# A change to a kernel

A Trainium2 kernel in raw Bass. Each change is traced through the code before it is run; then its result is given, and at the end why.

## The inputs

From the reference program:

~~~python
D_MODEL = 1024
BATCH = 1
SEQ = 1024
DEPTH = 1
D_MIX = 2 * D_MODEL
SSD_INNER = D_MIX // 2
SSD_HEAD_DIM = 64
SSD_HEADS = SSD_INNER // SSD_HEAD_DIM
SSD_GROUPS = 2
SSD_HEADS_PER_GROUP = SSD_HEADS // SSD_GROUPS
SSD_STATE = 128
CONV_WIDTH = 4
CONV_DIM = SSD_INNER + 2 * SSD_GROUPS * SSD_STATE
CHUNK = 128
POOL_WINDOWS = (2, 4, 8, 16)
POOL_WIDTH = D_MIX - SSD_INNER
POOL_GROUP_DIM = POOL_WIDTH // len(POOL_WINDOWS)
IN_PROJ_DIM = SSD_INNER + CONV_DIM + SSD_HEADS + POOL_WIDTH
MEM_LEN = 256
XATTN_HEADS = 4
XATTN_HEAD_DIM = D_MODEL // XATTN_HEADS
D_FF = int(math.ceil((8 * D_MODEL / 3) / 256) * 256)
EPS = 1e-6
DEPTH_2 = 2
GRID_W = 64
Q_BLOCK = 128
HEAD_DIM = 64
ROPE_THETA = 10000.0
A_HEADS = 8
A_KV_HEADS = 2
A_GROUPS = A_HEADS // A_KV_HEADS
A_Q = A_HEADS * HEAD_DIM
A_KV = A_KV_HEADS * HEAD_DIM
A_OUT = A_Q
B_HEADS = 8
B_NOPE = 64
B_ROPE = 32
B_V = 64
B_Q_LORA = 256
B_KV_LORA = 128
B_OUT = B_HEADS * B_V
C_HEADS = 16
C_KV_HEADS = 4
WINDOW = 128
def setup_inputs(seed=0):
    out = dict(first_inputs(seed))
    for name, value in second_inputs(seed + 1).items():
        if name != "x":
            out[name + "_2"] = value
    return out
def setup_inputs(seed=0):
    import zlib
    import numpy as np
    out = dict(_drawn_inputs(seed))
    spreads = {}
    factors = {'mix_norm': 2.966,
     'conv_b': 3.408,
     'd_skip': 8.0,
     'ssd_norm': 5.334,
     'pool_scale': 5.722,
     'xattn_norm': 8.0,
     'mem_norm': 8.0,
     'ffn_norm': 5.015,
     'final_norm': 2.715,
     'norm_w_2': 8.0,
     'ada_b_2': 4.521,
     'a_q_norm_2': 8.0,
     'a_k_norm_2': 8.0,
     'b_q_lora_norm_2': 8.0,
     'b_kv_lora_norm_2': 8.0,
     'b_w_uq_2': 3.525,
     'b_w_uk_2': 3.68,
     'c_sink_2': 8.0,
     'final_norm_2': 2.834}
    for name, (base, spread) in spreads.items():
        noise = np.random.default_rng([zlib.crc32(name.encode()), seed]).standard_normal(out[name].shape)
        drawn = base * np.exp(spread * noise) if base else spread * noise
        out[name] = __import__('jax').numpy.asarray(drawn.astype(out[name].dtype))
    for name, factor in factors.items():
        out[name] = (out[name] * factor).astype(out[name].dtype)
    return out
~~~

## The kernel

This version passes the check below. Parts that the changes do not touch are left out, as marked.

~~~python
import numpy as np
import concourse.bass as bass
from concourse import mybir
from concourse.alu_op_type import AluOpType as ALU
ACT = mybir.ActivationFunctionType
F32 = mybir.dt.float32
F32R = mybir.dt.float32r
AX = mybir.AxisListType.X
S = 1024
D = 1024
EPS = 1e-6
FF = 2816
# ... lines 13 to 23 left out
    def up(self, key=None):
        self.n += self.by
        if key is not None:
            assert self.table.get(key, self.n) == self.n, key
            self.table[key] = self.n
        return self.sem, self.by
    def to(self, key):
        return self.sem, self.table.get(key, 1) if self.sem is None else self.table[key]
    def here(self):
        return self.sem, self.n
class Paper:
    def wait_ge(self, sem, value):
        return self
    def then_inc(self, sem, by):
        return self
# ... lines 39 to 54 left out
        self.w_hi, self.w_lo, self.mm, self.hi, self.lo = m["w_hi"], m["w_lo"], m["mm"], m["hi"], m["lo"]
# ... lines 56 to 68 left out
    at = 0
# ... lines 70 to 77 left out
def const_layout():
    at = 0
    for name, n in (("ident", 128), ("ones", 128), ("causal", 128), ("rot", 128), ("heads", 128),
                    ("inv", 16), ("eps", 1), ("hmask", 4)):
# ... lines 82 to 86 left out
class Kernel:
    def __init__(self, dr, sb, ps):
        self.dr, self.sb, self.P, self.T = dr, sb, ps, sb["T"]
        self.H, self.XH, self.XL = sb["H"], sb["XH"], sb["XL"]
        self.AH, self.AL = sb["AH"], sb["AL"]
        self.order, self.no, self.end, self.count, self.tiles, self.ring = [], {}, {}, {}, {}, 0
# ... lines 93 to 104 left out
    def slabs(self, stage, aps, width=128, pairs=(0, 1, 2), whole=False):
        j = 0
        for n, ap in enumerate(aps):
# ... lines 108 to 110 left out
            for c0 in range(0, cols, cols if whole else width):
                self.ring += 1
                self.tiles[stage, j] = (pairs[self.ring % len(pairs)], min(width, cols - c0))
                self.end[i] = (stage, j)
# ... lines 115 to 117 left out
    def slab(self, name, ap, end):
        self.no[name] = len(self.order)
        self.end[len(self.order)] = end
# ... lines 121 to 194 left out
    def act_weights(self, e, i):
        if i < len(self.order):
            m = self.order[i].shape[1] * self.order[i].shape[2]
            e.wait_ge(*self.s.w[i % 2].to(i))
            if i > 1:
                e.wait_ge(*self.s.mm.to(self.end[i - 2]))
# ... lines 201 to 389 left out
    def dve_diagonal(self, e, name, v, diag, m):
        d = diag[:, 0:128 * m].rearrange("p (c l) -> p c l", l=128)
        e.wait_ge(*self.s.dve.here())
        e.tensor_tensor(d, self.con("ident").unsqueeze(1).to_broadcast([128, m, 128]),
                        v.unsqueeze(2).to_broadcast([128, m, 128]), ALU.mult).then_inc(*self.s.dve.up((name, "diag")))
# ... lines 395 to 429 left out
    def dve_half_diagonal(self, e, name, diag, h, eps=EPS):
# ... lines 431 to 443 left out
        e.tensor_tensor(diag[:, self.half_of(h)].rearrange("p (c l) -> p c l", l=128),
                        self.con("ident").unsqueeze(1).to_broadcast([128, 4, 128]),
                        v.unsqueeze(2).to_broadcast([128, 4, 128]), ALU.mult).then_inc(*self.s.dve.up((name, "diag", h)))
# ... lines 447 to 554 left out
        sb = self.sb
# ... lines 556 to 574 left out
        sb = self.sb
# ... lines 576 to 608 left out
    def dve_pool(self, e):
        sb = self.sb
# ... lines 611 to 617 left out
        def v(g):
            w = 2 << g
            VP, SA, SB = sb["pool_t"]
            def empty(e, j):
# ... lines 622 to 634 left out
                e.tensor_tensor(dst[:, 16:15 + w], src[:, 16:15 + w], self.con("inv")[:, 0:w - 1],
# ... lines 636 to 694 left out
    def act_conv(self, e):
        sb = self.sb
# ... lines 697 to 701 left out
        def end(e, n):
# ... lines 703 to 710 left out
        def empty(e, n):
# ... lines 712 to 716 left out
            if n:
                end(e, n - 1)
# ... lines 719 to 723 left out
        end(e, 11)
# ... lines 725 to 736 left out
        sb = self.sb
# ... lines 738 to 790 left out
    def dve_mem_norm(self, e):
# ... lines 792 to 794 left out
        e.tensor_tensor(ME, ME, self.sb["MR"][:, :].unsqueeze(1).to_broadcast([128, 8, 256]),
                        ALU.mult).then_inc(*self.s.dve.up("mem"))
    def act_softplus(self, e):
# ... lines 798 to 801 left out
        e.activation(q1, q1, ACT.Exp, scale=-1.0).then_inc(*self.s.act.up("exp"))
        e.wait_ge(*self.s.dve.to("one+"))
        e.activation(q3, q2, ACT.Ln).then_inc(*self.s.act.up("ln"))
    def dve_softplus(self, e):
# ... lines 806 to 810 left out
        e.wait_ge(*self.s.act.to("exp"))
# ... lines 812 to 862 left out
    def dve_dt_diagonals(self, e):
        dd = self.sb["dtq"][3][:, 0:128].rearrange("h (c g) -> h c g", c=8)
        e.wait_ge(*self.s.act.to("dec"))
        e.tensor_tensor(dd, self.sb["CD"][:, :].unsqueeze(2).to_broadcast([16, 8, 16]),
                        self.sb["consts"][0:16, 0:16].unsqueeze(1).to_broadcast([16, 8, 16]),
# ... lines 868 to 880 left out
    def act_dt_tokens(self, e):
        p3 = self.P[3]
        e.wait_ge(*self.s.mm.to("tokens"))
        e.activation(self.sb["TOK"][:, 0:256], p3[:, 0:256], ACT.Copy).then_inc(*self.s.act.up())
        e.activation(self.sb["TOK"][:, 256:384], p3[:, 512:640], ACT.Copy).then_inc(*self.s.act.up())
# ... lines 886 to 892 left out
    def tok(self, i, c):
        t = self.sb["TOK"][:, :].rearrange("p (i c h) -> p i c h", i=3, c=8)
        return t[:, i, c, :].unsqueeze(2).to_broadcast([128, 16, 64])
# ... lines 896 to 922 left out
        sb, s = self.sb, self.s
        pt, pb, pm, py = self.P
# ... lines 925 to 987 left out
        sb, s = self.sb, self.s
# ... lines 989 to 1000 left out
    def act_decay(self, e, n):
# ... lines 1002 to 1009 left out
        for g in range(2):
            x = RM[:, 8 * g:8 * g + 8, :]
            e.activation(x, x, ACT.Exp, scale=-1.0).then_inc(*self.s.act.up(("exp", n, g)))
    def pool_ssd(self, e):
        sb, s = self.sb, self.s
        a = VECS["d_skip"][0]
        skip = sb["vecs"][:, a:a + 8].unsqueeze(2).to_broadcast([128, 8, 128])
# ... lines 1017 to 1023 left out
        for n in range(8):
            if 1 < n:
                cd = sb["CDB"][:, :].rearrange("p (c h) -> p c h", c=7)[:, n - 1, :].unsqueeze(2)
                e.wait_ge(*s.dve.to(("st", n - 2)))
                e.tensor_tensor(self.hd(sb["STM"][:, :]), self.hd(sb["ST"][:, :]), cd.to_broadcast([128, 16, 64]),
# ... lines 1029 to 1042 left out
    def dve_ssd(self, e):
        sb, s = self.sb, self.s
        pt, pb, pm, py = self.P
        XS, ST = sb["XS"], sb["ST"][:, :]
        def weigh(n, g):
            x = self.rows_of(n)[:, 8 * g:8 * g + 8, :]
            cb = pb[:, 768 + 128 * g:896 + 128 * g].unsqueeze(1).to_broadcast([128, 8, 128])
            e.wait_ge(*s.act.to(("exp", n, g)))
# ... lines 1051 to 1061 left out
        for c in range(-1, 8):
            n, YT = c + 1, self.T[2 + c % 2]
            if n < 8:
# ... lines 1065 to 1073 left out
                e.tensor_tensor(pb[:, 768:1024].rearrange("p (g l) -> p g l", g=2),
                                pb[:, 512:768].rearrange("p (g l) -> p g l", g=2),
                                self.con("causal").unsqueeze(1).to_broadcast([128, 2, 128]),
# ... lines 1077 to 1163 left out
        sb, s = self.sb, self.s
# ... lines 1165 to 1196 left out
        sb, s = self.sb, self.s
# ... lines 1198 to 1239 left out
        sb, s = self.sb, self.s
# ... lines 1241 to 1276 left out
        sb, s, P = self.sb, self.s, self.P
# ... lines 1278 to 1336 left out
    def act_xattn(self, e):
        sb, s = self.sb, self.s
        for n in range(20):
# ... lines 1340 to 1345 left out
            if 1 <= n < 17:
                w = sb["WST"][(n - 1) % 4]
# ... lines 1348 to 1369 left out
    def dve_xattn(self, e):
        sb, s = self.sb, self.s
        for n in range(20):
            if 2 <= n < 18:
                self.dve_scale_two(e, sb["xP"][(n - 2) % 3], sb["WST"][(n - 2) % 4], ("xsc", n - 2),
# ... lines 1375 to 1378 left out
            if n < 16:
                e.wait_ge(*s.mm.to(("xs", n)))
                e.tensor_reduce(sb["WST"][n % 4][:, 0:2], self.x_scores(n), AX, ALU.max,
# ... lines 1382 to 1434 left out
    def dve_ada(self, e, n):
# ... lines 1436 to 1438 left out
        if k == 0:
            e.wait_ge(*(self.s.mm.to(("ada", n // 8 - 1)) if n else self.s.act.to("sc")))
# ... lines 1441 to 1482 left out
        s, sb = self.s, self.sb
# ... lines 1484 to 1501 left out
    def act_ffn(self, e):
        s, T, a = self.s, self.T, VECS["c_2"][0]
        e.activation(self.sb["SC"][:, :], self.sb["vecs"][:, a:a + 8], ACT.Silu).then_inc(*s.act.up("sc"))
# ... lines 1505 to 1532 left out
    def dve_ffn(self, e):
        s, T, sb = self.s, self.T, self.sb
# ... lines 1535 to 1589 left out
        e.memset(self.sb["WST"][1][:, 0:1], EPS * EPS).then_inc(*s.dve.up())
# ... lines 1591 to 1594 left out
    def both_weights(self):
        return self.sb["WST"][0][:, 0:8]
# ... lines 1597 to 1607 left out
    def act_two_norms(self, e):
# ... lines 1609 to 1615 left out
        eps2 = self.sb["WST"][1][:, 0:1]
# ... lines 1617 to 1634 left out
        def add(j, h=0):
# ... lines 1636 to 1739 left out
        n, gain, at, _, _ = self.latent(name)
# ... lines 1741 to 1752 left out
        n, _, at, hi, _ = self.latent(name)
# ... lines 1754 to 1764 left out
        n, _, at, hi, lo = self.latent(name)
# ... lines 1766 to 1787 left out
        before = "va" if name == ("ka",) else ((("qa", name[1] - 1) if name[1] else ("ka",)), 1)
# ... lines 1789 to 1809 left out
    def act_rotary_halves(self, e, name):
        x = self.T[0]
        e.wait_ge(*self.s.dve.to((name, "end")))
# ... lines 1813 to 1822 left out
    def dve_rotary_end(self, e, name):
# ... lines 1824 to 1843 left out
        e.tensor_tensor(x, x, y, ALU.mult).then_inc(*s.dve.up((name, "end")))
# ... lines 1845 to 1899 left out
            self.act_latent(e, "lq", j)
            if j:
                self.act_first_norm(e)
                self.act_latent_squares(e, "lq")
        def keys_latent(e, j):
            self.act_latent(e, "ck", j)
            self.act_latent_end(e, "lq")
        self.act_tiles(e, "lq", queries_latent)
        self.act_tiles(e, "va", lambda e, j: (value(e, j), self.act_latent_root(e, "lq")))
        self.act_tiles(e, "ck", keys_latent)
        for stage in EVEN:
            task = self.BEHIND.get(stage)
            if stage[0] == "g":
                empty = lambda e, j, stage=stage: gate(e, stage[1])
            elif stage[0] == "kr":
                empty = rope_key
            else:
                empty = lambda e, j, stage=stage: self.act_rotary(e, stage)
            if task == "va":
                behind = self.act_turn_values
            elif task == "ck roots":
                behind = lambda e: self.act_latent_root(e, "ck")
            elif task == "ck":
                behind = lambda e: self.act_latent_end(e, "ck")
            else:
                behind = task and (lambda e, task=task: self.act_rotary_end(e, task))
                if task:
                    empty = lambda e, j, own=empty, task=task: (own(e, j), self.act_rotary_halves(e, task))
            self.act_tiles(e, stage, empty, behind and {0: behind})
    def act_latent_root(self, e, name):
        self.act_roots(e, name, self.P[3][:, 0:8], 0, 128 * self.latent(name)[0], self.s.mm.to((name, "roots")))
    def dve_latent_root(self, e, name):
        v = self.dve_roots(e, name, 8, 0, 128 * self.latent(name)[0])
        self.dve_diagonal(e, name, v, self.T[2], 8)
    def dve_even(self, e):
        def queries_latent(e, j):
            if j:
                self.dve_square(e, "lq", j)
                self.dve_first_norm(e)
        self.dve_tiles(e, "lq", queries_latent)
        self.dve_tiles(e, "va", lambda e, j: None, {0: lambda e: self.dve_latent_root(e, "lq")})
        self.dve_tiles(e, "ck", lambda e, j: None, {0: lambda e: self.dve_latent_end(e, "lq")})
        for stage in EVEN:
            task = self.BEHIND.get(stage)
            if task == "va":
                behind = self.dve_turn_values
            elif task == "ck roots":
                behind = lambda e: self.dve_latent_root(e, "ck")
            elif task == "ck":
                behind = lambda e: self.dve_latent_end(e, "ck")
            else:
                behind = task and (lambda e, task=task: self.dve_rotary_end(e, task))
            self.dve_tiles(e, stage, lambda e, j: None, behind and {0: behind})
    def beside(self, n):
        h, i = n // 8, n % 8
        plain = {1: ("k", 0), 3: ("k", 1), 5: ("q", 0), 7: ("q", 1)}
        if h < 7:
            return {5: ("cos",), 9: ("sin",), 13: ("sum",), 17: ("key rope", 0), 25: ("rope", 0, 0, 0),
                    27: ("rope", 0, 0, 1), 29: ("rope", 0, 1, 0), 31: ("rope", 0, 1, 1), 33: ("rope end", 0),
                    35: ("v", 0, 0), 37: ("v", 0, 1), 39: ("v", 0, 2), 41: ("v", 0, 3)}.get(n)
        if h == 16:
            return {2: ("gate", 0), 3: ("gate", 1), 4: ("gate", 2), 5: ("gate", 3)}.get(i)
        nxt = h - 7
        out = {1: {1: ("q", 0), 3: ("q", 1), 5: ("k", 0), 6: ("key rope", 1), 7: ("k", 1)},
               2: {1: ("k", 0), 2: ("v", 1, 0), 3: ("k", 1), 4: ("v", 1, 1), 5: ("q", 0), 6: ("v", 1, 2), 7: ("q", 1)},
               3: {1: ("k", 0), 2: ("v", 1, 3), 3: ("k", 1), 5: ("q", 0), 7: ("q", 1)},
               4: {0: ("rope", 1, 0, 0), 1: ("rope", 1, 0, 1), 2: ("rope", 1, 1, 0), 3: ("rope", 1, 1, 1),
                   4: ("rope end", 1), 5: ("k", 0), 6: ("k", 1), 7: ("q", 0)},
               5: {0: ("q", 1, 4), 1: ("k", 0), 3: ("k", 1), 5: ("q", 0), 7: ("q", 1)},
               8: {}}.get(nxt, plain).get(i)
        if out and out[0] in ("q", "k"):
            return out[0], (out[2] if len(out) > 2 else nxt), out[1]
        return out
    def operands(self, n):
        sb, h = self.sb, n // 8 % 8
        if n < 64:
            kv = h // 4
            return [(sb["QS"][h], sb["KH2"][kv]), (sb["QS"][h], sb["KL2"][kv])], sb["VA"][:, :, kv, :]
        (qh, ql), (kh, kl) = sb["QB"][h % 2], sb["KB"][h % 2]
        return [(qh, kh), (ql, kh), (qh, kl)], sb["VB"][h // 4][:, :, h % 4, :]
# ... lines 1980 to 1987 stand in the diff
        return (n - 7) // 2 % 2
    def px(self, n):
        return self.T[n % 3]
    def turned(self, d):
        return self.P[2][:, 512 * d:512 * d + 512].rearrange("p (k q) -> p k q", k=4)
    def probs(self, name, n, d):
        return self.sb[name][n // 2 % 2][:, 4 * d:4 * d + 4, 128 * (n % 2):128 * (n % 2) + 128]
    def head_ready(self, n):
        s, h, i = self.s, n // 8 - 8, n % 8
        if n < 64 or i not in (0, 4):
            return []
        if i == 4:
            return [(s.lo, ("q", h, 1))]
        return [(s.q[h % 2][0], h), (s.q[h % 2][1], h), (s.lo, ("key rope", h % 2)), (s.lo, ("k", h, 1)), (s.lo, ("q", h, 0))]
    def pe_attention(self, e):
        s = self.s
        free = [[*self.emptied[3]], [*self.emptied[3]]]
        def wait(tokens):
            for count, key in tokens:
                e.wait_ge(*count.to(key))
        def turned(n):
            for d in range(2):
                if n:
                    e.wait_ge(*s.lo.to(("pt", n - 1, d)))
                elif d == 0:
                    self.pe_place(e, 2)
                e.wait_ge(*s.pool.to(("sc", n)))
                for k in range(4):
                    c = 512 * d + 128 * k
                    ins = self.turn(e, self.P[2][:, c:c + 128], self.px(n)[:, c:c + 128])
                ins.then_inc(*s.mm.up(("t", n, d)))
        def scores(n):
            passes, i, p = self.operands(n)[0], n % 8, self.P[n % 2]
            if n > 1:
                e.wait_ge(*s.act.to(("exp", n - 2)))
            else:
                self.pe_place(e, n)
            wait(self.head_ready(n))
            qs = slice(128 * i, 128 * i + 128)
            for k in range(2):
                ks = slice(512 * k, 512 * k + 512)
                for m, (a, c) in enumerate(passes):
                    ins = e.matmul(p[:, ks], a[:, qs], c[:, ks], start=m == 0, stop=m == len(passes) - 1)
            ins.then_inc(*s.mm.up(("s", n)))
        def values(n, part):
            u, v = n // 2 % 2, self.operands(n)[1]
            PH, PL, o = self.sb["PTH"][u], self.sb["PTL"][u], self.pv(u)[:, 0:256]
            if part == 0:
                wait(free[u])
                e.wait_ge(*s.lo.to(("pt", n, 1)))
                if n % 8 == 1 and n > 64:
                    e.wait_ge(*s.lo.to(("v", (n - 64) // 32, 3)))
            for k in range(4 * part, 4 * part + 4):
                if k:
                    e.matmul(o[0:64, :], v[:, k, 0:64], PL[:, k, :], start=False, stop=False, skip_group_check=True)
                ins = e.matmul(o, v[:, k, :], PH[:, k, :], start=k == 0, stop=k == 7, skip_group_check=True)
                if k == 0:
# ... lines 2045 to 2051 stand in the diff
            return [w[:, 0] for w in self.halves(i)]
        def beside(n, job):
            u, kind = self.bank(n), job[0]
            o = self.pv(u)
            if kind in ("rope", "v", "q", "k"):
                wait(free[u])
            if kind == "rope":
                g, j, t = job[1:]
                wh, wl = slab("rv", g)
                ts = slice(512 * t, 512 * t + 512)
                for k in range(2):
                    c = slice(256 * k + 128 * j, 256 * k + 128 * j + 128)
                    ins = self.three(e, o, wh[:, c], wl[:, c], self.sb["CQH"][:, k, ts], self.sb["CQL"][:, k, ts],
                                     k == 0, k == 1)
                ins.then_inc(*s.mm.up(("bank", "r", g, j, t)))
                free[u] = [(s.dve, job)]
            elif kind == "v":
                g, part = job[1:]
                wh, wl = slab("rv", g)
                for k in range(2):
                    ts = slice(256 * part + 128 * k, 256 * part + 128 * k + 128)
                    ins = self.three(e, o[:, 256 * k:256 * k + 256], self.sb["CKH"][:, 0, ts], self.sb["CKL"][:, 0, ts],
                                     wh[:, 512:768], wl[:, 512:768], True, True)
                ins.then_inc(*s.mm.up(("bank", "v", g, part)))
                free[u] = [(s.lo, job)]
            elif kind == "q":
                h, t = job[1:]
                wh, wl = slab("qk", h // 4)
                ts = slice(512 * t, 512 * t + 512)
                for k in range(2):
                    c = slice(256 * k + 64 * (h % 4), 256 * k + 64 * (h % 4) + 64)
                    ins = self.three(e, o[0:64, :], wh[:, c], wl[:, c], self.sb["CQH"][:, k, ts],
                                     self.sb["CQL"][:, k, ts], k == 0, k == 1)
                ins.then_inc(*s.mm.up(("bank", "q", h, t)))
                free[u] = [(s.lo, job)]
            elif kind == "k":
                h, t = job[1:]
                wh, wl = slab("qk", h // 4)
                c, ts = slice(512 + 64 * (h % 4), 576 + 64 * (h % 4)), slice(512 * t, 512 * t + 512)
                ins = self.three(e, o[0:64, :], wh[:, c], wl[:, c], self.sb["CKH"][:, 0, ts], self.sb["CKL"][:, 0, ts],
                                 True, True)
                ins.then_inc(*s.mm.up(("bank", "k", h, t)))
                free[u] = [(s.lo, job)]
        e.wait_ge(*s.lo.to((("qa", 3), 1)))
        e.wait_ge(*s.dve.to(("kl", 1)))
        for n in range(134):
            if 0 <= n - 3 < 128:
                turned(n - 3)
            if n < 128:
                scores(n)
            job = self.beside(n)
            if job:
                beside(n, job)
            at, part = (n - 4, 0) if n % 2 else (n - 5, 1)
# ... lines 2106 to 2112 stand in the diff
        s, sb = self.s, self.sb
        scale_b = float(np.float32(96.0) ** np.float32(-0.5))
        y6, y7, rp = sb["O"][:, 6, :], sb["O"][:, 7, :], slice(64, 96)
        def beside(n, job):
            u, kind = self.bank(n), job[0]
            o = self.pv(u)
            if kind == "sum":
                e.wait_ge(*s.dve.to("keys"))
                e.activation(y6[rp, :], y6[0:32, :], ACT.Copy).then_inc(*s.act.up("keys"))
            elif kind == "key rope":
                c = job[1]
                e.wait_ge(*s.act.to("keys"))
                if c:
                    e.wait_ge(*s.mm.to(("pv", 31)))
                e.activation(sb["KB"][c][0][rp, :], y6[rp, :], ACT.Copy).then_inc(*s.hi.up(job))
            elif kind == "rope end":
                e.wait_ge(*s.dve.to(("queries", job[1])))
                e.activation(sb["RQH"][:, :], self.T[3], ACT.Copy).then_inc(*s.hi.up(job))
            elif kind == "v":
                g, part = job[1:]
                src = o.rearrange("p (k h d) -> p k h d", k=2, h=4)
                e.wait_ge(*s.mm.to(("bank", "v", g, part)))
                e.activation(sb["VB"][g][:, 2 * part:2 * part + 2, :, 0:64], src, ACT.Copy).then_inc(*s.hi.up(job))
            elif kind == "q":
                h, t = job[1:]
                e.wait_ge(*s.mm.to(("bank", "q", h, t)))
                e.activation(sb["QB"][h % 2][0][0:64, 512 * t:512 * t + 512], o[0:64, :], ACT.Copy,
                             scale=scale_b).then_inc(*s.hi.up(job))
            elif kind == "k":
                h, t = job[1:]
                e.wait_ge(*s.mm.to(("bank", "k", h, t)))
                e.activation(sb["KB"][h % 2][0][0:64, 512 * t:512 * t + 512], o[0:64, :],
                             ACT.Copy).then_inc(*s.hi.up(job))
            elif kind == "gate":
                j = job[1]
                e.wait_ge(*s.gl[j].to("back"))
                e.activation(sb["GA"][:, j, :], sb["GA"][:, j, :], ACT.Silu).then_inc(*s.act.up(("gate", j)))
        e.wait_ge(*s.lo.to((("qa", 3), 1)))
        e.activation(y7[0:64, :], sb["KR"][:, :], ACT.Copy).then_inc(*s.act.up("y7"))
        for n in range(134):
            at = n - 3
            if 0 <= at < 128:
                for d in range(2):
                    e.wait_ge(*s.mm.to(("t", at, d)))
                    if at > 3:
                        e.wait_ge(*s.mm.to(("pv", at // 2 - 2)))
                    e.activation(self.probs("PTH", at, d), self.turned(d), ACT.Copy).then_inc(*s.hi.up(("pt", at, d)))
            at = n - 1
            if 0 <= at < 128:
                w = sb["WST"][at % 4]
                e.wait_ge(*s.dve.to(("max", at)))
                if at > 2:
                    e.wait_ge(*s.mm.to(("t", at - 3, 1)))
                e.activation(self.px(at), self.P[at % 2], ACT.Exp, bias=w[:, 0:1],
                             accum_out=w[:, 1:2]).then_inc(*s.act.up(("exp", at)))
            job = self.beside(n)
            if job:
                beside(n, job)
            for i, position in self.WEIGHTS.items():
                if position == n:
# ... lines 2173 to 2183 stand in the diff
        scale_b = float(np.float32(96.0) ** np.float32(-0.5))
        y6, y7, rp = sb["O"][:, 6, :], sb["O"][:, 7, :], slice(64, 96)
        def beside(n, job):
            u, kind = self.bank(n), job[0]
            o = self.pv(u)
            if kind == "cos":
                e.wait_ge(*s.rt.to("in"))
                e.tensor_tensor(y6[0:32, :], y7[0:32, :], KRT[0:32, 0, :], ALU.mult).then_inc(*s.dve.up())
            elif kind == "sin":
                e.tensor_tensor(y7[0:32, :], y7[32:64, :], KRT[32:64, 1, :], ALU.mult).then_inc(*s.dve.up("sin"))
            elif kind == "sum":
                e.wait_ge(*s.dve.to("sin"))
                e.tensor_tensor(y6[0:32, :], y6[0:32, :], y7[0:32, :], ALU.add).then_inc(*s.dve.up("keys"))
            elif kind == "key rope":
                kh, kl = sb["KB"][job[1]]
                self.dve_low(e, job, kl[rp, :], y6[rp, :], kh[rp, :])
            elif kind == "rope":
                g, j, t = job[1:]
                ts = slice(512 * t, 512 * t + 512)
                if g == 0 and j + t == 0:
                    e.wait_ge(*s.g[7].to("even"))
                elif j + t == 0:
                    e.wait_ge(*s.lo.to(("rope end", 0)))
                    e.wait_ge(*s.q[1][0].to(3))
                    e.wait_ge(*s.q[1][1].to(3))
                e.wait_ge(*s.mm.to(("bank", "r", g, j, t)))
                e.scalar_tensor_tensor(out=(self.T[3], y7)[j][:, ts], in0=o, scalar=scale_b, in1=KRT[:, j, ts],
                                       op0=ALU.mult, op1=ALU.mult).then_inc(*s.dve.up(job))
            elif kind == "rope end":
                x = self.T[3]
                e.wait_ge(*s.dve.to(("rope", job[1], 1, 1)))
                e.tensor_tensor(x, x, y7, ALU.add).then_inc(*s.dve.up(("queries", job[1])))
                self.dve_low(e, job, sb["RQL"][:, :], x, sb["RQH"][:, :])
            elif kind == "v":
                g, part = job[1:]
                self.dve_low(e, job, sb["VB"][g][:, 2 * part:2 * part + 2, :, 64:128],
                             o.rearrange("p (k h d) -> p k h d", k=2, h=4),
                             sb["VB"][g][:, 2 * part:2 * part + 2, :, 0:64])
            elif kind == "q":
                h, t = job[1:]
                ts = slice(512 * t, 512 * t + 512)
                qh, ql = sb["QB"][h % 2]
                e.wait_ge(*s.hi.to(job))
                e.scalar_tensor_tensor(out=ql[0:64, ts], in0=o[0:64, :], scalar=scale_b,
                                       in1=qh[0:64, ts].bitcast(F32), op0=ALU.mult,
                                       op1=ALU.subtract).then_inc(*s.lo.up(job))
                if (h, t) == (7, 0):
                    e.wait_ge(*s.q[1][0].to(7))
                    e.wait_ge(*s.q[1][1].to(7))
            elif kind == "k":
                h, t = job[1:]
                ts = slice(512 * t, 512 * t + 512)
                kh, kl = sb["KB"][h % 2]
                self.dve_low(e, job, kl[0:64, ts], o[0:64, :], kh[0:64, ts])
            elif kind == "gate":
                self.dve_gate(e, job[1])
        for n in range(134):
            at = n - 2
            if 0 <= at < 128:
                w = sb["WST"][at % 4]
                e.wait_ge(*s.act.to(("exp", at)))
                if at > 3:
                    e.wait_ge(*s.pool.to(("sc", at - 4)))
                e.reciprocal(w[:, 2:3], w[:, 1:2]).then_inc(*s.dve.up(("inv", at)))
            at = n - 3
            if 0 <= at < 128:
                for d in range(2):
                    self.dve_low(e, ("pt", at, d), self.probs("PTL", at, d), self.turned(d), self.probs("PTH", at, d))
            if n < 128:
                e.wait_ge(*s.mm.to(("s", n)))
                e.tensor_reduce(sb["WST"][n % 4][:, 0:1], self.P[n % 2], AX, ALU.max,
                                negate=True).then_inc(*s.dve.up(("max", n)))
            job = self.beside(n)
            if job:
                beside(n, job)
# ... lines 2259 to 2279 stand in the diff
        e.wait_ge(*s.act.to("y7"))
        e.dma_start(self.sb["KRT"][:, :, :], self.dr["rope_b"]).then_inc(*s.rt.up("in"))
        self.sp_weights(e, self.no["qk", 1] + 1)
        for h in range(8):
            r = 32 * (h % 4)
            e.wait_ge(*s.lo.to(("rope end", h // 4)))
            e.wait_ge(*s.mm.to(self.pair_free(h)))
            for n, name in enumerate(("RQH", "RQL")):
                e.dma_start(self.sb["QB"][h % 2][n][64:96, :].bitcast(F32),
                            self.sb[name][r:r + 32, :].bitcast(F32)).then_inc(*s.q[h % 2][n].up(h))
            if h == 0:
                self.sp_weights(e, self.no["eo", 0] + 1)
            elif h == 3:
                self.sp_weights(e, self.no["eo", 1] + 1)
            elif h == 5:
                e.wait_ge(*s.mm.to(("pv", 47)))
                for j in range(4):
                    e.dma_start(self.sb["GA"][:, j, :], self.dr["gT"][:, j, :]).then_inc(*s.gl[j].up("back"))
        e.wait_ge(*s.mm.to(("bank", "q", 7, 1)))
        self.sp_reload(e, "back2")
    def sp_even_out(self, e):
        e.wait_ge(*self.s.mm.to(("s", 127)))
        for j in range(4, 8):
            e.dma_start(self.sb["GA"][:, j, :], self.dr["gT"][:, j, :]).then_inc(*self.s.gl[j].up("back"))
        self.sp_weights(e, self.no["vo", 0] + 3)
    def pe_even_out(self, e):
        s = self.s
        self.pe_linear(e, "eo", self.AH, self.AL, lambda k: [(s.lo, ("eo", k))], lambda j: [(s.dve, ("h5", j))],
                       paired=True, upto=7)
        self.pe_last_by_halves(e, "eo", self.AH, self.AL, lambda j: [(s.dve, ("h5", j))], {
            2: lambda e: self.pe_half_roots(e, "n5", self.T[2], 0),
            5: lambda e: self.pe_half_spread(e, "n5", self.T[2], 0)})
    def act_even_out(self, e):
        s, GA = self.s, self.sb["GA"]
        for j in range(8):
            if 3 <= j < 7:
                e.wait_ge(*s.gl[j + 1].to("back"))
                e.activation(GA[:, j + 1, :], GA[:, j + 1, :], ACT.Silu).then_inc(*s.act.up(("gate", j + 1)))
            e.wait_ge(*s.dve.to(("gate", j)))
            e.activation(self.AH[:, j, :], self.sb["O"][:, j, :], ACT.Copy).then_inc(*s.hi.up(("eo", j)))
        def empty(e, j):
            e.wait_ge(*s.dve.to(("h5", j)))
            self.act_square(e, "n5", j, self.H[:, j, :])
        self.act_tiles(e, "eo", empty, upto=7)
        self.act_half_square(e, "n5", "h5", 0)
        self.act_half_root(e, "n5", 0)
        self.act_half_shifted(e, "x5", 1, 0, 0)
        self.act_half_shifted(e, "x5", 1, 0, 1)
        self.act_weights(e, self.no["eo", 7] + 2)
        self.act_half_square(e, "n5", "h5", 1)
        self.act_half_shifted(e, "x5", 1, 0, 2)
        self.act_half_root(e, "n5", 1)
        for k in range(3, 8):
            self.act_half_shifted(e, "x5", 1, 0, k)
        for k in range(8):
            self.act_half_shifted(e, "x5", 1, 1, k)
    def act_half_square(self, e, norm, name, h):
        ts = self.half_of(h)
        e.wait_ge(*self.s.dve.to((name, 7) if h else (name, 7, 0)))
        if h == 0:
            e.wait_ge(*self.s.dve.to((norm, "sum", 5)))
        e.activation(self.T[1][:, ts], self.H[:, 7, ts], ACT.Square).then_inc(*self.s.act.up((norm, "sq", 7, h)))
    def dve_even_out(self, e):
        s = self.s
        for j in range(8):
            if 3 <= j < 7:
                self.dve_gate(e, j + 1)
            self.dve_low(e, ("eo", j), self.AL[:, j, :], self.sb["O"][:, j, :], self.AH[:, j, :])
        self.dve_tiles(e, "eo", lambda e, j: self.dve_gated_sum(e, "eo", j, 0, "h5", "back2", "n5"), upto=7)
        scaled = lambda h, k: self.dve_half_scaled(e, "n5", "x5", lambda k: self.mod(1, 1, k), h, k)
        low = lambda h, k: self.dve_half_low(e, "x5", 1, h, k)
        self.dve_half_gated(e, "eo", 0, "h5", "back2", 0)
        self.dve_half_sum(e, "n5", 0)
        self.dve_half_diagonal(e, "n5", self.T[2], 0)
        scaled(0, 0)
        scaled(0, 1)
        low(0, 0)
        self.dve_half_gated(e, "eo", 0, "h5", "back2", 1)
        low(0, 1)
        self.dve_half_sum(e, "n5", 1)
# ... lines 2360 to 2425 left out
        s, T, sb = self.s, self.T, self.sb
# ... lines 2427 to 2477 left out
        s, T, sb = self.s, self.T, self.sb
# ... lines 2479 to 2506 left out
        at = 0 if n % 8 == 0 else 2
# ... lines 2508 to 2518 left out
    def sp_windowed(self, e):
# ... lines 2520 to 2522 left out
        for j in range(4):
# ... lines 2524 to 2526 left out
            e.dma_start(self.T[j], self.dr["gT"][:, j, :]).then_inc(*s.gl[j].up("end"))
# ... lines 2528 to 2531 left out
        for j in range(4, 8):
            e.wait_ge(*s.lo.to(("oo", j - 4)))
            e.dma_start(self.T[j % 4], self.dr["gT"][:, j, :]).then_inc(*s.gl[j].up("end"))
    def pe_windowed(self, e):
        s, sb, P = self.s, self.sb, self.P
# ... lines 2537 to 2595 left out
    def act_windowed(self, e):
        s, sb = self.s, self.sb
# ... lines 2598 to 2606 left out
        for n in range(68):
# ... lines 2608 to 2616 left out
            if 0 <= at < 64:
                w, p3 = sb["WST"][at % 4], self.w_scores(at)
# ... lines 2619 to 2632 left out
    def dve_windowed(self, e):
        s, sb = self.s, self.sb
# ... lines 2635 to 2637 left out
        for n in range(68):
            at = n - 2
            if 0 <= at < 64:
                w = sb["WST"][at % 4]
# ... lines 2642 to 2650 left out
            if n < 64:
                e.wait_ge(*s.mm.to(("ws", n)))
                e.tensor_reduce(sb["WST"][n % 4][:, 0:2], self.w_scores(n), AX, ALU.max,
# ... lines 2654 to 2656 left out
    def pool_windowed(self, e):
        s = self.s
        for n in range(64):
            x = self.w_probs(n)
            r = self.sb["WST"][n % 4][:, 4:6].unsqueeze(2).to_broadcast([128, 2, x.shape[2]])
# ... lines 2662 to 2685 left out
    def dve_odd_out(self, e):
        s, T = self.s, self.T
        e.wait_ge(*s.act.to(("wo", 31)))
        def gate(j):
            e.wait_ge(*s.gl[j].to("end"))
# ... lines 2691 to 2777 left out
    def gpsimd(self, e):
        self.pool_ssd(e)
        self.pool_attention(e)
# ... lines 2781 to 2801 left out
def places(nc):
    K = 1024
    size = {"H": 32 * K, "X": 64 * K, "A": 64 * K, "W": 24 * K, "T": 16896, "C": 7520}
    at, o = {}, 16512
    for name, n in size.items():
        at[name] = o
# ... lines 2808 to 2816 left out
    sb = {}
# ... lines 2818 to 2824 left out
    for name, n, dt in (("vecs", NVEC, F32), ("consts", NCONST, F32), ("identr", 128, F32R), ("AT", 128, F32),
                        ("MOD", 48, F32), ("SC", 8, F32), ("GM", 8, F32), ("RS", 40, F32), ("STAT", 16, F32), ("TOK", 384, F32)):
        sb[name] = put(name, "C", None, [128, n], dt)
    sb["WST"] = [put(f"WST{i}", "C", None, [128, 8], F32) for i in range(4)]
# ... lines 2829 to 2831 left out
        sb[name] = [put(f"{name}{j}", "A", 16 * K * i + 8 * K * j, [128, 2, S], F32R) for j in range(2)]
# ... lines 2833 to 2841 left out
        sb[name] = [put(f"{name}{u}", "X", 8 * K + 8 * K * i + 4 * K * u, [128, 1024], F32) for u in range(2)]
    for i, name in enumerate(("ST", "STM")):
        sb[name] = put(name, "X", 24 * K + 4 * K * i, [128, 1024], F32)
# ... lines 2845 to 2849 left out
        sb[name] = put(name, "H", 4 * K * i, [16, 1024], F32)
# ... lines 2851 to 2925 left out
    sb = places(nc)
# ... lines 2927 to 2959 left out
def lay_consts():
# ... lines 2961 to 2968 left out
    inv = f(10000.0) ** (-np.arange(0, 32, 2, dtype=f) / f(32))
    turn = lambda n: np.arange(n, dtype=f)[None, :] * inv[p % 16][:, None]
# ... lines 2971 to 2973 left out
    c["inv"] = np.tile(f(1.0) / np.arange(1, 17, dtype=f), (128, 1))
# ... lines 2975 to 2988 left out
def lay(inputs):
# ... lines 2990 to 2998 left out
    rope = np.stack([w[..., 64:96], w[..., 64 + other]], axis=3)
    k, v = (x[n][0].reshape(128, 2, 256).transpose(1, 0, 2) for n in ("b_w_uk_2", "b_w_uv_2"))
    arrays["w_rv"] = np.concatenate([flat(rope), v], axis=2)
# ... lines 3002 to 3015 left out
~~~

## The check

Each version is built for the chip and then run in the instruction-level simulator with its race detector on. The run must end, and the outputs must be finite and agree with the reference within bounds. A version can fail by a data race, a semaphore race, a deadlock, NaN or inf, wrong values, a read of memory that it has not written, or a refusal by the build. The simulator fills memory that was never written with NaN and refuses most reads of bytes that still belong to an earlier tile.

## Change 1, to the kernel above

~~~diff
--- before.py
+++ after.py
@@ -1980,8 +1980,9 @@
     def result(self, p):
         h = p // 4 % 8
         return self.sb["O"][64 * (h % 2):64 * (h % 2) + 64, 4 * (p // 32) + h // 2, 256 * (p % 4):256 * (p % 4) + 256]
-    def half(self, u):
-        return self.sb["TOK"][64 * u:64 * u + 64, 0:256]
+    def half(self, p):
+        a = 64 * (p // 4 % 2)
+        return self.sb["TOK"][a:a + 64, 0:256]
     def pv(self, u):
         return self.P[3][:, 512 * u:512 * u + 512]
     def bank(self, n):
@@ -2045,7 +2046,7 @@
                     e.matmul(o[0:64, :], v[:, k, 0:64], PL[:, k, :], start=False, stop=False, skip_group_check=True)
             if part:
                 ins.then_inc(*s.mm.up(("pv", n // 2)))
-                free[u] = [(s.dve, ("o", n // 2))]
+                free[u] = [(s.act, ("half", n // 2))]
         def slab(name, g):
             i = self.no[name, g]
             e.wait_ge(*s.w_lo.to(i))
@@ -2106,7 +2107,7 @@
             if 0 <= at < 128:
                 values(at, part)
         self.emptied = {0: [(s.act, ("exp", 126))], 1: [(s.act, ("exp", 127))], 2: [(s.lo, ("pt", 127, 1))],
-                        3: [(s.dve, ("o", 63))]}
+                        3: [(s.act, ("half", 63))]}
     def pair_free(self, h):
         return (("s", 47), ("s", 63))[h] if h < 2 else ("s", 64 + 8 * (h - 2) + 7)
     def act_attention(self, e):
@@ -2173,11 +2174,14 @@
                     self.act_weights(e, self.no[i])
             if n % 2 == 0 and 0 <= n - 5 < 128:
                 p = (n - 5) // 2
-                u = p % 2
+                o = self.pv(p % 2)
                 e.wait_ge(*s.mm.to(("pv", p)))
-                if p > 1:
-                    e.wait_ge(*s.dve.to(("o", p - 2)))
-                e.activation(self.half(u), self.pv(u)[64:128, 0:256], ACT.Copy).then_inc(*s.act.up(("half", p)))
+                if p:
+                    e.wait_ge(*s.pool.to(("o", p - 1)))
+                if p == 48:
+                    e.wait_ge(*s.lo.to(("rope end", 1)))
+                e.activation(self.result(p), o[0:64, 0:256], ACT.Copy).then_inc(*s.act.up())
+                e.activation(self.half(p), o[64:128, 0:256], ACT.Copy).then_inc(*s.act.up(("half", p)))
     WEIGHTS = {("rv", 1): 57, ("qk", 1): 88, ("eo", 0): 92, ("eo", 1): 121}
     def dve_attention(self, e):
         s, sb, KRT = self.s, self.sb, self.sb["KRT"]
@@ -2259,21 +2263,25 @@
             for i, position in self.WEIGHTS.items():
                 if position == n:
                     self.dve_weights(e, self.no[i])
+    def pool_attention(self, e):
+        s = self.s
+        for n in range(134):
+            if n < 128:
+                w = self.sb["WST"][n % 4]
+                e.wait_ge(*s.act.to(("exp", n)))
+                e.wait_ge(*s.dve.to(("inv", n)))
+                e.wait_ge(*s.pool.here())
+                e.tensor_tensor(self.px(n), self.px(n), w[:, 2:3].to_broadcast([128, 1024]),
+                                ALU.mult).then_inc(*s.pool.up(("sc", n)))
             if n % 2 == 0 and 0 <= n - 5 < 128:
                 p = (n - 5) // 2
                 e.wait_ge(*s.act.to(("half", p)))
-                e.tensor_tensor(self.result(p), self.pv(p % 2)[0:64, 0:256], self.half(p % 2),
-                                ALU.add).then_inc(*s.dve.up(("o", p)))
-    def pool_attention(self, e):
-        s = self.s
-        for n in range(128):
-            r = self.sb["WST"][n % 4][:, 2:3].to_broadcast([128, 1024])
-            e.wait_ge(*s.act.to(("exp", n)))
-            e.wait_ge(*s.dve.to(("inv", n)))
-            e.tensor_tensor(self.px(n), self.px(n), r, ALU.mult).then_inc(*s.pool.up(("sc", n)))
+                e.wait_ge(*s.pool.here())
+                e.tensor_tensor(self.result(p), self.result(p), self.half(p), ALU.add).then_inc(*s.pool.up(("o", p)))
     def dve_gate(self, e, j):
         O = self.sb["O"][:, j, :]
         e.wait_ge(*self.s.act.to(("gate", j)))
+        e.wait_ge(*self.s.pool.to(("o", 8 * j + 7)))
         e.tensor_tensor(O, O, self.sb["GA"][:, j, :], ALU.mult).then_inc(*self.s.dve.up(("gate", j)))
     def sp_attention(self, e):
         s = self.s
~~~

### Trace

1. The diff, hunk by hunk.
- `half(p)`: the TOK slice now starts at partition 64 * (p // 4 % 2), columns 0:256. It was indexed by bank u.
- `values`: `free[u]`, the guard of PSUM bank pv(u), becomes `(s.act, ("half", n // 2))`.
- `self.emptied[3]` becomes `(s.act, ("half", 63))`.
- ACT tail: two copies out of the bank, o[0:64] into `result(p)` in O and o[64:128] into `half(p)`. The waits are mm pv p, pool ("o", p - 1), and at p == 48 lo ("rope end", 1).
- The DVE add is removed. The Pool loop grows to 134 trips, gains `s.pool.here()` waits and the add, and counts ("o", p).
- `dve_gate` gains a wait for pool ("o", 8 * j + 7).

2. Do the Pool add's operands match and stay in SBUF? `result(p)` has h = p // 4 % 8 and start 64 * (h % 2). Since h % 2 equals p // 4 % 2, `half(p)` starts on the same partition.
- p = 0: both at 0. p = 4: both at 64. p = 37: h = 1, both at 64. p = 63: h = 7, both at 64.
- Columns are 256 on each side. The Trainium skill's PSUM page bars GpSimd from PSUM; here ACT has already moved both operands into SBUF.

3. Can half(p) be overwritten early? Four consecutive p share one slice, where earlier there were two alternating ones. ACT waits `s.pool.to(("o", p - 1))` before either copy, and that count is on the add that read the slice. For p = 0 there is no earlier add of this stage; pv 0 depends on sc 0 and sc 1, which follow `pool_ssd` on the Pool queue. Old TOK readers on other engines stood before the earlier version's first half write too, and that write had no extra wait at p = 0.

4. Does the add see both copies? The first copy does `then_inc(*s.act.up())` and the second carries ("half", p), a later value of the same ACT counter. Reaching it needs the first increment. Pool waits for that value.

5. Is the bank safe when PE reuses it? The two ACT copies are its last readers, and "half" covers both. For p = 0, PE finishes pv 0 at n = 6, and `free[0]` is half 0. The next user of bank 0 is a side job at n = 7 or 8 ((n - 7) // 2 = 0), or pv 2 at n = 9; each does `wait(free[u])`. For p = 63 the guard passes to `emptied[3]`. DVE no longer reads the bank in this step, so no DVE access to it is left uncovered. Whether unseen lines still ask for s.dve ("o", …) is not printed; no printed line does.

6. Does the new ring ACT → Pool → ACT deadlock? Pool adds p at trip 2p + 6, after sc(2p + 6). ACT copies p at trip 2p + 6, after exp(2p + 5).
- p = 1: ACT trip 8 needs o 0, at Pool trip 6 behind sc 6. That needs exp 6 (ACT trip 7, already issued) and inv 6 (DVE trip 8, at its start).
- DVE trip 7 before it needs max 7 from scores(7), which needs exp 5 from ACT trip 6. Nothing there needs ACT's copies at trip 8.
- Middle, p = 41: ACT trip 88 needs o 40, Pool trip 86, hence inv 86 at the start of DVE trip 88. DVE trip 87 has side job q in bank (87 - 7) // 2 % 2 = 0. PE waits there for half 40, at ACT trip 86, which needs o 39, Pool trip 84, and inv 84 at DVE trip 86. The chain descends.
- ACT's part of a side job comes before its copies in the same trip, so DVE's `s.hi` wait at trip 87 is met first.
- Last: p = 63 at ACT trip 132 needs o 62, Pool trip 130, where sc has ended. Pool adds 61, 62, 63 at trips 128, 130, 132, inside `range(134)`.
No cycle appears.

7. Can ACT's writes into O hit scratch? y6 and y7 are O[:, 6] and O[:, 7]. `result(p)` reaches index 6 for p = 48..55 and index 7 for p = 56..63. Formerly DVE wrote these in order behind its own reads. Now ACT waits lo ("rope end", 1) at p = 48, trip 102. That job is at n = 92; its `dve_low` follows the add that reads y7, and ("key rope", 1), the last read of y6, is at n = 70 on the same lo counter. ACT keeps program order, so p = 49..63 stand behind that wait. Waiting at 102 for trip 92 cannot block.

8. DVE waits q[1] for 7 after job ("q", 7, 0), which `beside` places at n = 117, just before the old add p = 56 at n = 118. If RQH or RQL shared bytes with O[:, 7], moving that write off DVE would drop this guard. The placement is not printed. ACT at p = 56 waits o 55, behind sc(116) on Pool, which waits inv(116). DVE issues inv(116) at trip 118, after its q[1] waits at 117. So the old guard still reaches ACT whichever way the layout is.

9. What of O[:, 0] to O[:, 5] at the first write? ACT p = 0 waits pv 0, which follows DVE's ("pt", 1, 1), all earlier PE work and Pool's sc 1. The DVE work it may outrun in trips 5 and 6 touches y6, y7, KRT, WST, PTH, PTL, P[2] and the score banks, not O[:, 0]. The rt wait at n = 5 concerns KRT. O's earlier tenants are left out.

10. Are the readers of O ordered? Row j holds p = 8j..8j + 7 for j < 4, and 4 + (p // 4 % 8) // 2 gives the same for j ≥ 4: p = 56..63 is row 7. `dve_gate` waits o 8j + 7, the last of its row. Gate 0 at n = 130 needs o 7 and gate 7 needs o 63. ACT's AH copy waits for the gate, and DVE's low part comes after both.

11. Pool's own order: `s.pool.here()` stands before sc and before the add, which covers the skill's warning that Pool instructions do not order the Q7 cores. sc still waits exp and inv, and inv(at) still waits sc(at - 4), so WST columns are not overwritten early. Pool increments the one pool counter in issue order.

12. Are the ACT copies legal and the values unchanged? They are fp32 reads of PSUM to SBUF, 64 partitions, between starts 0 and 64; ACT already shifts partitions in `y6[rp, :]` from `y6[0:32, :]`. The sum is the same two fp32 terms, so the result should not move.

13. Weighing: no fault follows from the printed lines. The riskiest access is ACT's write into O[:, 6] and O[:, 7], scratch that DVE owned. It is closed by `e.wait_ge(*s.lo.to(("rope end", 1)))` and, for a hidden sharing of bytes, by `s.pool.to(("o", p - 1))`. What remains is O's unseen placement and unseen users of the old key. The forecast is a pass.

Verdict before the run: it passes the check (chance of passing: 84 in 100).

### Result

The version passed the check. It also gave the right result on a Trainium2 chip.

## Why change 1 passed

A near version failed with a data race:

~~~text
RaceCondition: Serialization hazard (Pool instruction with Q7 core 4 reading SBUF partitions 64-79 then Pool instruction with Q7 core 0 reading SBUF partitions 64-79): the earlier instruction is Pool instruction #52 and engine Pool is only synchronized with Pool instructions through #50 when the current instruction issues; two Q7 cores both reading, or both writing, the same 16 SBUF partitions at the same time can corrupt data and hang the Pool engine (seen on trn2 hardware). Make the Pool engine wait for the earlier instruction's completion before it issues the current one.
Earlier instruction:
[cut]
~~~

From that version to this one:

~~~diff
--- before.py
+++ after.py
@@ -2271,4 +2271,5 @@
                 e.wait_ge(*s.act.to(("exp", n)))
                 e.wait_ge(*s.dve.to(("inv", n)))
+                e.wait_ge(*s.pool.here())
                 e.tensor_tensor(self.px(n), self.px(n), w[:, 2:3].to_broadcast([128, 1024]),
                                 ALU.mult).then_inc(*s.pool.up(("sc", n)))
@@ -2276,4 +2277,5 @@
                 p = (n - 5) // 2
                 e.wait_ge(*s.act.to(("half", p)))
+                e.wait_ge(*s.pool.here())
                 e.tensor_tensor(self.result(p), self.result(p), self.half(p), ALU.add).then_inc(*s.pool.up(("o", p)))
     def dve_gate(self, e, j):
~~~

The easiest place to break is Pool's new mix of start partitions. The multiply `self.px(n)` covers 128 partitions from 0. The add on `self.result(p)` and `self.half(p)` starts at 64 whenever `p // 4 % 2` is 1, first at p = 4, trip 14, right after the multiply of n = 14. The Q7 cores count from the operand's start partition (settled fact), so partitions 64-79 belong to core 4 in the multiply and core 0 in the add.

The near version lacked only the two `e.wait_ge(*s.pool.here())` lines, and its message names cores 4 and 0 on 64-79. The pair is likely the n = 14 multiply (#52) and the p = 4 add. The wait on ("half", 4) implies ("o", 3), likely #50, but neither later multiply, n = 13 or n = 14.

The `here()` before the add makes Pool wait for the earlier instruction's completion. The `here()` before the multiply closes the reverse pair, add p = 4 then the multiply of n = 15, whose exp and inv waits do not carry ("o", 4); that pair alone is not run.

The rule is the message's: two cores must not both read, or both write, the same 16 partitions at once. The skill's GPSIMD page warns of the related stale read. The kernel before the change had no start-64 add in `pool_attention`.

The trace in hindsight. The forecast was right. Step 11 decided it, but thinly: it cited the `here()` waits without setting the add's start 64 (step 2) against the multiply's start 0, so the core clash on 64-79 went unnamed.

Step 5 is false in "a side job at n = 7 or 8": `beside` gives no job there. The first job that uses a bank is ("rope", 0, 0, 0) at n = 25, so the next user of bank 0 is pv 2 at n = 9. The guard holds either way.

Steps 8 and 9 left the placement of O open, and step 5 left unseen users of the old ("o", …) key open. The pass settles these for this build in the simulator; the chip run showed a right result.

To carry over. When work moves onto the Pool queue, compare the start partitions of neighbouring Pool instructions: where they differ and the ranges overlap, look for a wait on the earlier one's completion, in both orders.
